# A change to a kernel

A Trainium2 kernel in raw Bass for eight cores. Each change is traced through the code before it is run; then its result is given, and at the end why.

## The inputs

From the reference program:

~~~python
D_MODEL = 1024
BATCH = 8
SEQ = 2048
DEPTH = 2
DEC_BATCH = 128
DEC_SEQ = 8
PAST_LEN = 16384
PAGE_SIZE = 128
MIX = D_MODEL
W_A = MIX // 4
W_B = MIX // 4
W_C = MIX // 4
W_D = MIX - W_A - W_B - W_C
K_A = 3
H_B = 4
DV = W_B // H_B
DK = DV // 2
GATE_RANK = 16
GATE_TAU = 16.0
GLA_CHUNK = 16
K_C = 31
H_D = 4
D_CHUNK = 128
D_FF = 4 * D_MODEL
ALPHA = (2 * DEPTH) ** 0.25
BETA = (8 * DEPTH) ** -0.25
LN_EPS = 1e-5
SEG = (3 * W_A, H_B * DK, H_B * DK, W_B, W_B, GATE_RANK, 2 * W_C, 2 * W_D)
IN_COLS = int(sum(SEG))
SPLIT_AT = tuple(int(s) for s in np.cumsum(SEG)[:-1])
kernel_name = 'hymba_style_conv_gla_conformer_gmlp_step'
def setup_inputs(seed: int = 0) -> dict:
    key = jax.random.key(seed)
    ks = jax.random.split(key, 32)
    def nrm(k, shape, s):
        return jax.random.normal(k, shape, jnp.float32) * s
    return {
        'x_prompt': nrm(ks[0], (BATCH, SEQ, D_MODEL), 1.0),
        'x_sample': nrm(ks[1], (DEC_BATCH, DEC_SEQ, D_MODEL), 1.0),
        'state_conv_a': nrm(ks[2], (DEPTH, DEC_BATCH, K_A - 1, W_A), 1.0),
        'state_gla': nrm(ks[3], (DEPTH, DEC_BATCH, H_B, DK, DV), 0.5),
        'state_conv_c': nrm(ks[4], (DEPTH, DEC_BATCH, K_C - 1, W_C), 0.5),
        'w_in': nrm(ks[5], (DEPTH, D_MODEL, IN_COLS), D_MODEL ** -0.5),
        'a_conv_w': nrm(ks[6], (DEPTH, K_A, W_A), K_A ** -0.5),
        'b_gate_w2': nrm(ks[7], (DEPTH, GATE_RANK, H_B * DK), GATE_RANK ** -0.5),
        'b_gate_b': nrm(ks[8], (DEPTH, H_B * DK), 0.01),
        'b_norm_g': 1.0 + nrm(ks[9], (DEPTH, W_B), 0.01),
        'c_conv_w': nrm(ks[10], (DEPTH, K_C, W_C), K_C ** -0.5),
        'c_conv_b': nrm(ks[11], (DEPTH, W_C), 0.01),
        'c_ln_g': 1.0 + nrm(ks[12], (DEPTH, W_C), 0.01),
        'c_ln_b': nrm(ks[13], (DEPTH, W_C), 0.01),
        'd_ln_g': 1.0 + nrm(ks[14], (DEPTH, W_D), 0.01),
        'd_ln_b': nrm(ks[15], (DEPTH, W_D), 0.01),
        'd_ws': nrm(ks[16], (DEPTH, H_D, D_CHUNK, D_CHUNK), D_CHUNK ** -0.5),
        'd_bs': 1.0 + nrm(ks[17], (DEPTH, H_D, D_CHUNK), 0.01),
        'w_out': nrm(ks[18], (DEPTH, MIX, D_MODEL), BETA * MIX ** -0.5),
        'ln1_g': 1.0 + nrm(ks[19], (DEPTH, D_MODEL), 0.01),
        'ln1_b': nrm(ks[20], (DEPTH, D_MODEL), 0.01),
        'w_ff1': nrm(ks[21], (DEPTH, D_MODEL, D_FF), D_MODEL ** -0.5),
        'w_ff2': nrm(ks[22], (DEPTH, D_FF, D_MODEL), BETA * D_FF ** -0.5),
        'ln2_g': 1.0 + nrm(ks[23], (DEPTH, D_MODEL), 0.01),
        'ln2_b': nrm(ks[24], (DEPTH, D_MODEL), 0.01),
    }
~~~

## The kernel

This version passes the check below. Parts that the changes do not touch are left out, as marked.

~~~python
import numpy as np
import ml_dtypes
from contextlib import ExitStack
import concourse.bass as bass
import concourse.mybir as mybir
from concourse.bass_utils import run_bass_kernel_spmd
F32 = mybir.dt.float32
BF16 = mybir.dt.bfloat16
ALU = mybir.AluOpType
AF = mybir.ActivationFunctionType
AX = mybir.AxisListType
DEPTH = 2
ALPHA = float((2 * DEPTH) ** 0.25)
EPS = 1e-5
NCV = 77
NSB = 4
SMP = 2
NBLK = NSB * DEPTH
NACC = 9
WCOLS = 4224
ON_DVE = (1, 3, 5)
MT = [(1024, 1552), (512, 1024), (0, 512), (1552, 2064), (2064, 2576)]
def layer(k):
    return k // NSB
def has_sample(k):
    return k % NSB == SMP
def is_last(k):
    return k % NSB == NSB - 1
def nchunks(k):
    return 5 if has_sample(k) else 4
def toks(k):
    return [(0, 512, "p")] + ([(512, 128, "s")] if has_sample(k) else [])
def pairs(k):
    return [(0, 2), (2, 2)] + ([(4, 1)] if has_sample(k) else [])
def gid(k, c):
    return 16 if c == 4 else (k % NSB) * 4 + c
def acc_seq(k, c):
    return 4 * k + sum(1 for q in range(k) if has_sample(q)) + c
MORDER = [0, 1, 2, 4, 3]
PLAIN = list(range(2, 18))
AHEAD = [2, 3, 6, 4, 5, 7, 10, 8, 9, 11, 14, 12, 13, 15, 16, 17]
def ff_tiles(k):
    return PLAIN if has_sample(k) else AHEAD
FRING = [("m", 0, ti) for ti in MORDER[2:]] + [("f", k, j) for k in range(NBLK) for j in ff_tiles(k)]
MRING = [("m", 0, 0), ("m", 0, 1), ("f", 0, 0), ("f", 0, 1)]
for _k in range(1, NBLK):
    MRING += [("m", _k, ti) for ti in MORDER] + [("f", _k, 0), ("f", _k, 1)]
PLACE = {t: ("fr", i) for i, t in enumerate(FRING)}
PLACE.update({t: ("mr", i) for i, t in enumerate(MRING)})
DEPTH_OF = {"fr": 3, "mr": 2}
def tile_before(tile):
    ring, i = PLACE[tile]
    j = i - DEPTH_OF[ring]
    return None if j < 0 else (FRING if ring == "fr" else MRING)[j]
def tile_after(tile):
    ring, i = PLACE[tile]
    lst = FRING if ring == "fr" else MRING
    j = i + DEPTH_OF[ring]
    return lst[j] if j < len(lst) else None
def image_of(tile):
    kind, k, j = tile
    return layer(k) * 23 + (j if kind == "m" else 5 + j)
def last_use(tile):
    kind, k, j = tile
    if kind == "m":
        t = len(toks(k)) - 1
        return {0: ("g", k, 1, t), 1: ("k", k, t), 2: ("ab", k, 1, t), 3: ("ca", k, 1, t), 4: ("du", k, 1, t)}[j]
    if j < 2:
        return ("op", k, nchunks(k) - 1, j)
    q, r = divmod(j - 2, 4)
    if r < 2:
        return ("up", k, q, r * 4 + 3, len(toks(k)) - 1)
    return ("dn", k, q, r - 2, nchunks(k) - 1)
def first_stage(tile):
    kind, k, j = tile
    if kind == "m":
        return {0: ("lr", k), 1: ("ah", k, 0), 2: ("ac", k, 0), 3: ("cg", k, 0), 4: ("dv", k, 0)}[j]
    if j < 2:
        return ("op", k, 0, j)
    q, r = divmod(j - 2, 4)
    return ("up", k, q, r * 4) if r < 2 else ("dn", k, q, r - 2, 0)
def last_stage(tile):
    kind, k, j = tile
    if kind == "m":
        return {0: ("g", k, 1), 1: ("k", k), 2: ("ab", k, 1), 3: ("ca", k, 1), 4: ("du", k, 1)}[j]
    if j < 2:
        return ("op", k, nchunks(k) - 1, j)
    q, r = divmod(j - 2, 4)
    return ("up", k, q, r * 4 + 3) if r < 2 else ("dn", k, q, r - 2, nchunks(k) - 1)
PE_US = {"turn": 0.45, "lr": 1.73, "v": 1.75, "gate": 0.87, "g": 1.73, "ah": 1.73, "q": 1.73, "k": 1.73, "ktr": 0.25,
         "ac": 1.73, "ab": 1.73, "aconv": 0.65, "sc": 0.25, "ds": 0.11, "go": 0.25, "gt": 0.25, "cg": 1.73, "ca": 1.73,
         "cconv": 6.7, "csum": 0.87, "dv": 1.75, "du": 1.73, "sp": 0.45, "op": 1.73, "tr": 0.45, "up": 1.73, "dn": 1.73,
         "sg": 0.5, "sd": 0.25, "si": 0.15}
def us_of(stage):
    t = PE_US.get(stage[0], 0.0)
    if has_sample(stage[1]) and stage[0] in ("lr", "g", "ah", "q", "k", "ac", "ab", "cg", "ca", "du", "up"):
        t *= 1.25
    if stage[0] == "cconv" and stage[2] == 1:
        t = 1.8
    return t
def room_of(stage):
    if stage[0] in ("pause", "cpad"):
        return 4.0 if stage[0] == "pause" else 3.0
    if stage[0] in ("sd", "sg"):
        return 2.0
    if stage[0] == "turn":
        return 3.5
    return max(us_of(stage), 0.7) if us_of(stage) else 0.0
def mixer_stages(k):
    s = has_sample(k)
    out = []
    if s:
        out += [("aload", k)]
    n = nchunks(k)
    if k < 2:
        out += [("pause", k), ("x0", k, 0)]
        for c in range(n):
            out += ([("x0", k, c + 1)] if c + 1 < n else []) + [("turn", k, c)]
    else:
        for c in range(n):
            out += ([("pause", k)] if c == 0 else []) + [("turn", k, c)] + ([("xr", k, c + 2)] if c + 2 < n else [])
    if k % NSB == 0:
        out += [("mcon", k), ("dw", k)]
    out += [("lr", k), ("v", k, 0), ("gate", k), ("v", k, 1)]
    if s:
        out += [("v", k, 2)]
    out += [("g", k, 0), ("scan", k), ("g", k, 1), ("ah", k, 0), ("ah", k, 1), ("q", k), ("k", k)] + ([("ahist", k)] if s else [])
    out += [("ac", k, 0), ("kmask", k), ("ac", k, 1), ("ktr", k), ("ab", k, 0), ("ab", k, 1), ("sc", k, 0), ("ds", k, 0), ("aconv", k, 0), ("aconv", k, 1)]
    if s or is_last(k):
        out += [("aout", k)]
    out += [("sc", k, 1), ("ds", k, 1), ("dv", k, 0), ("go", k, 0)] + ([("dw2", k)] if k % NSB == 0 else [])
    out += [("sc", k, 2), ("ds", k, 2), ("dv", k, 1), ("go", k, 1), ("gn", k, 0), ("sc", k, 3), ("ds", k, 3)]
    if s:
        out += [("s0", k), ("dv", k, 2)]
    out += [("dn1", k), ("du", k, 0), ("du", k, 1), ("gnb", k, 0), ("go", k, 2), ("dn2", k), ("gt", k, 0), ("go", k, 3), ("gn", k, 1)]
    if is_last(k):
        out += [("gout", k)]
    if s:
        out += [("sp", k, 0), ("sp", k, 1), ("sp", k, 2), ("sc", k, 4), ("gnb", k, 1), ("gt", k, 1), ("sgm", k, 0), ("sgm", k, 1)]
        for r in range(4):
            out += [("sg", k, r)] + ([("sgm", k, r + 2)] if r < 2 else [])
        out += [("si", k), ("gn", k, 2), ("cpad", k), ("gnb", k, 2), ("gt", k, 2), ("sdm", k, 0), ("sdm", k, 1)]
        for r in range(4):
            out += [("sd", k, r)] + ([("sdm", k, r + 2)] if r < 2 else [])
        out += [("sout", k), ("cload", k), ("cg", k, 0), ("cg", k, 1), ("ca", k, 0), ("ca", k, 1), ("cst", k)]
    else:
        out += [("cg", k, 0), ("sp", k, 0), ("cg", k, 1), ("sp", k, 1), ("gnb", k, 1), ("ca", k, 0), ("gt", k, 1), ("ca", k, 1)]
    for t in range(len(toks(k))):
        out += [("cconv", k, t, 0), ("cconv", k, t, 1), ("csum", k, t), ("cn", k, t)]
    if s or is_last(k):
        out += [("cout", k)]
    return out
def op_stages(k):
    return [("op", k, c, ch) for c in range(nchunks(k)) for ch in range(2)]
def up_stages(k, q):
    return [("up", k, q, hc) for hc in range(8)]
def dn_stages(k, q):
    return [("dn", k, q, ch, c) for ch in range(2) for c in range(nchunks(k))]
def weave(fs, ms):
    total, mtotal = sum(us_of(x) for x in fs), sum(room_of(x) for x in ms)
    out, done, mdone, prev, j = [], 0.0, 0.0, 0.0, 0
    for x in fs:
        out.append(x)
        done += us_of(x)
        while j < len(ms):
            room = room_of(ms[j])
            if mdone - (0.0 if room else 0.7 * prev) > mtotal * min(1.0, 1.05 * done / total):
                break
            out.append(ms[j])
            mdone += room
            prev = room or prev
            j += 1
    return out + ms[j:]
def mix(xs, ys, first):
    out = xs[:first]
    rest = xs[first:]
    for i in range(max(len(rest), len(ys))):
        out += ys[i:i + 1] + rest[i:i + 1]
    return out
def spread(xs, ys, lead, step):
    out, j, at = [], 0, lead
    for i, x in enumerate(xs):
        out.append(x)
        while j < len(ys) and i + 1 >= at:
            out.append(ys[j])
            j += 1
            at += step
    return out + ys[j:]
def ff_parts(k):
    if has_sample(k):
        return [x for q in range(3) for x in up_stages(k, q) + dn_stages(k, q)], up_stages(k, 3), dn_stages(k, 3)
    u = [up_stages(k, q)[h:h + 4] for q in range(4) for h in (0, 4)]
    d = [dn_stages(k, q) for q in range(4)]
    return u[0] + u[1] + u[2] + d[0] + u[3] + u[4] + d[1] + u[5] + u[6] + d[2], u[7], d[3]
def tail_stages(k):
    _, ups, dn = ff_parts(k)
    if k + 1 == NBLK:
        return ups + dn
    n = nchunks(k + 1)
    return spread(ups, op_stages(k + 1), 1, 0.5) + spread(dn, [("tr", k + 1, c) for c in range(n)], len(dn) - n - 1, 1)
def all_stages():
    first = op_stages(0) + [("tr", 0, c) for c in range(nchunks(0))]
    turns = [x for x in mixer_stages(1) if x[0] in ("pause", "x0", "turn")]
    rest = [x for x in mixer_stages(1) if x not in turns]
    fs = ff_parts(0)[0]
    out = mixer_stages(0) + spread(first[:8], turns, 1, 0.4) + weave(first[8:] + fs[:20], rest) + fs[20:] + tail_stages(0)
    for k in range(1, NBLK):
        fs = ff_parts(k)[0]
        out += (weave(fs, mixer_stages(k + 1)) if k + 1 < NBLK else fs) + tail_stages(k)
    return out
def with_followers(stages):
    todo, out, now = [], [], 0.0
    def later(us, *stage):
        todo.append((now + us, len(out) + len(todo), stage))
    later(0.0, "ln", 0, 0)
    later(0.0, "ln", 0, 1)
    for c in range(min(NACC, len(CHUNKS))):
        later(0.0 if c < 4 else 20.0, "al", *CHUNKS[c])
    for i, j in enumerate([0, 1] + ff_tiles(0)):
        later(8.0 * i, "wy", 0, j)
    for s in stages:
        while todo and min(todo)[0] <= now:
            x = min(todo)
            todo.remove(x)
            out.append(x[2])
        due = []
        if s[0] == "tr":
            due = [("n0", s[1], 0, s[2]), ("n1", s[1], s[2]), ("n1b", s[1], s[2]), ("nc", s[1], s[2])]
        elif s[0] in ("x0", "op") and acc_seq(s[1], s[2]) >= NACC:
            k, c = CHUNKS[acc_seq(s[1], s[2]) - NACC]
            due = [("n0", k, 1, c), ("n2", k, c), ("n2b", k, c)]
        for x in sorted(todo):
            if x[2] in due:
                todo.remove(x)
                out.append(x[2])
        out.append(s)
        now += us_of(s)
        k = s[1]
        if s[0] == "op" and s[3]:
            later(0.9, "n0", k, 0, s[2])
            later(2.0, "n1", k, s[2])
            later(4.5, "n1b", k, s[2])
            if s[2] < 2:
                later(4.6, "nc", k, s[2])
        elif s[0] == "dn" and s[2] == 3 and s[3]:
            c = s[4]
            later(0.9, "n0", k, 1, c)
            later(2.0, "n2", k, c)
            later(4.5, "n2b", k, c)
            later(7.0, "st", k, c)
            a = acc_seq(k, c) + NACC
            if a < len(CHUNKS):
                later(11.0, "al", *CHUNKS[a])
            if c == nchunks(k) - 1 and k == NSB - 1:
                later(9.0, "ln", k + 1, 1)
        if s[0] == "tr" and s[2] + 2 < nchunks(k):
            later(0.0, "nc", k, s[2] + 2)
        if s[0] == "tr" and s[2] >= nchunks(k) - 2 and 1 <= k < NBLK - 1:
            later(0.0, "xr", k + 1, s[2] - nchunks(k) + 2)
        if s[0] == "tr" and s[2] == nchunks(k) - 1 and k == NSB - 1:
            later(1.0, "ln", k + 1, 0)
    while todo:
        x = min(todo)
        todo.remove(x)
        out.append(x[2])
    return out
def with_transfers(stages):
    first, last = {}, {}
    for t in PLACE:
        first.setdefault(first_stage(t), []).append(t)
        last.setdefault(last_stage(t), []).append(t)
    out = [("wl", t[1], t) for t in [("m", 0, 0), ("m", 0, 1)] + FRING[:3]]
    for s in stages:
        for t in first.get(s, ()):
            if t[0] == "m" and t[1] == 0:
                out.append(("ws", 0, t))
        out.append(s)
        for t in last.get(s, ()):
            if tile_after(t):
                out.append(("wl", tile_after(t)[1], tile_after(t)))
        if s[0] == "dn" and 0 < s[1] < NSB and s[4] == 1:
            i = (s[1] - 1) * 8 + s[2] * 2 + s[3]
            if i < 23:
                out.append(("wx", s[1], i))
    return out
CHUNKS = [(k, c) for k in range(NBLK) for c in range(nchunks(k))]
STAGES = with_transfers(with_followers(all_stages()))
ROWS = [({"x0": "turn", "xr": "turn", "nc": "tr"}[s[0]],) + s[1:] for s in STAGES if s[0] in ("x0", "xr", "nc")]
ROW_SEQ = {s: i for i, s in enumerate(ROWS)}
class Tally:
    def __init__(self, known=None):
        self.known = known
        self.now = {}
        self.mark = {}
        self.where = {}
        self.turn = {}
    def up(self, name, key, by, value=None):
        assert (name, key) not in self.mark, (name, key)
        self.now[name] = self.mark[name, key] = value or self.now.get(name, 0) + by
    def at(self, name, key):
        return self.known.mark[name, key] if self.known else 1
class Port:
    def __init__(self, e, sems):
        self.e = e
        self.sems = sems
        self.seen = {}
    def wait_ge(self, name, value):
        if self.seen.get(name, 0) < value:
            self.e.wait_ge(self.sems(name), value)
            self.seen[name] = value
class Buf:
    def __init__(self, t, pstride, off, n):
        self.t = t
        self.pstride = pstride
        self.off = off
        self.n = n
    def ap(self, off, dims, parts=128, p0=0):
        return bass.AP(self.t, p0 * self.pstride + self.off + off, [[self.pstride, parts]] + [list(d) for d in dims])
    def c(self, c0, n, parts=128, p0=0):
        return self.ap(c0, [[1, n]], parts, p0)
    def sub(self, lo, n):
        return Buf(self.t, self.pstride, self.off + lo, n)
class Region:
    def __init__(self, t, size):
        self.h = {BF16: t, F32: t.bitcast(F32)}
        self.size = size
        self.top = 0
    def at(self, top):
        self.top = top
        return self
    def take(self, n, dt):
        esz = 4 if dt == F32 else 2
        b0 = (self.top + 63) // 64 * 64
        self.top = b0 + n * esz
        assert self.top <= self.size, ("region", self.top, self.size)
        return Buf(self.h[dt], self.size // esz, b0 // esz, n)
class Scratch:
    def __init__(self, r1, r2, k):
        s = has_sample(k)
        self.NT = NT = 640 if s else 512
        NCH = NT // 128
# ... lines 342 to 373 left out
        LC = self.LC = 30 + 512 + (16 * 38 if s else 0)
# ... lines 375 to 392 left out
        LA = self.LA = 2 + 512 + (160 if s else 0)
# ... lines 394 to 408 left out
def DAP(t, off, dims):
    return bass.AP(t, off, [list(d) for d in dims])
def write_program(tally):
    nc = bass.Bass("TRN2", target_bir_lowering=False)
    def din(name, shape, dt=F32):
        return nc.dram_tensor(name, shape, dt, kind="ExternalInput")
    def dout(name, shape):
        return nc.dram_tensor(name, shape, F32, kind="ExternalOutput")
    def dint(name, shape, dt):
        return nc.dram_tensor(name, shape, dt, kind="Internal")
# ... lines 419 to 448 left out
    with st:
        made = {}
        def sems(name):
            if name not in made:
                made[name] = st.enter_context(nc.semaphore(name))
            return made[name]
        def up(name, *key):
            tally.up(name, key, 1)
            return sems(name), 1
        def up16(name, *key):
            tally.up(name, key, 16)
            return sems(name), 16
        def at(name, *key):
            return name, tally.at(name, key)
        def mk(name, n, dt):
            return Buf(st.enter_context(nc.sbuf_tensor("s_" + name, [128, n], dt)), n, 0, n)
        NTX = 640
# ... lines 466 to 496 left out
        r1 = Region(st.enter_context(nc.sbuf_tensor("scr1", [128, R1 // 2], BF16)), R1)
        r2 = Region(st.enter_context(nc.sbuf_tensor("scr2", [128, R2 // 2], BF16)), R2)
        scr = [Scratch(r1, r2, k) for k in range(NBLK)]
        pst = st.enter_context(nc.psum_tensor("pst", [128, 4096], F32))
# ... lines 501 to 503 left out
        POOLS = {"M": (0, 3), "G": (3, 1), "F": (4, 4)}
        taken = {p: 0 for p in POOLS}
        def take(pe, *key):
            pool = {"up": "F", "dn": "F", "go": "G"}.get(key[0], "M")
            b0, n = POOLS[pool]
            i, b = taken[pool] // n, b0 + taken[pool] % n
            taken[pool] += 1
            if i:
                pe.wait_ge("free%d" % b, i)
            tally.where[key], tally.turn[key] = b, i + 1
            return bank_b[b] if key[0] in ("turn", "ktr", "gt", "tr") else bank_f[b]
        def full(*key):
            return up("full%d" % tally.where[key], *key)
        def bank_no(*key):
            return (tally.known or tally).where.get(key, 0)
        def bank(*key):
            return (bank_b if key[0] in ("turn", "ktr", "gt", "tr") else bank_f)[bank_no(*key)]
        def got(*key):
            return at("full%d" % bank_no(*key), *key)
        def free(*key):
            name = "free%d" % bank_no(*key)
            tally.up(name, key, 1, tally.turn[key])
            return sems(name), 1
        def read(*key):
            return at("free%d" % bank_no(*key), *key)
        def mixed(k):
            return got("op", k, nchunks(k) - 1, 1)
        def slot_of(tile):
            r, i = PLACE[tile]
            d = DEPTH_OF[r]
            return "%s%d" % (r, i % d), ring[r][i % d]
        def landed(tile):
            return at(("c" if tile[:2] == ("m", 0) else "") + slot_of(tile)[0], tile)
        def wbuf(tile):
            return slot_of(tile)[1]
        def wcols(tile):
            if tile[0] == "m":
                return MT[tile[2]][1] - MT[tile[2]][0]
            return 512
        def wsrc(l, tile):
            kind, _, j = tile
            if kind == "m":
                c0, c1 = MT[j]
                return DAP(win_d, l * 1024 * 2576 + c0, [[2576, 128], [128 * 2576, 8], [1, c1 - c0]])
            if j < 2:
                return DAP(wout_d, l * 1024 * 1024 + 512 * j, [[1024, 128], [128 * 1024, 8], [1, 512]])
            q, r = divmod(j - 2, 4)
            if r < 2:
                return DAP(wff1_d, l * 1024 * 4096 + 512 * (2 * q + r), [[4096, 128], [128 * 4096, 8], [1, 512]])
            return DAP(wff2_d, l * 4096 * 1024 + q * 1024 * 1024 + (r - 2) * 512, [[1024, 128], [128 * 1024, 8], [1, 512]])
        def wimg(tile):
            n = wcols(tile)
            return DAP(wc_d, image_of(tile) * 128 * WCOLS, [[WCOLS, 128], [1, 8 * n]])
        def acc(k, c):
            return accr[acc_seq(k, c) % NACC]
        def hidden(k, q, hc, t0, n):
            h = 8 * q + hc
            return hbuf.c((h % 8) * NTX + t0, n) if has_sample(k) else hbuf.c((h % 12) * 512 + t0, n)
        def stat(k, w, c):
            return fst.sub((w * 5 + c) * 16, 16)
        def xin(k, c):
            return rows[ROW_SEQ["turn", k, c] % 2]
        def castb(k, c):
            return rows[ROW_SEQ["tr", k, c] % 2]
        def cv(l, col):
            return cvec.c(l * NCV + col, 1)
        def tview(buf, base, n, kind):
            return buf.ap(base, [[1, n]]) if kind == "p" else buf.ap(base, [[8, 16], [1, 8]])
        def cview(buf, j, L, H, n, kind, shift=0):
            return buf.ap(j * L + shift, [[1, n]]) if kind == "p" else buf.ap(j * L + H + 512 + shift, [[H + 8, 16], [1, 8]])
        def tensor(pe):
            def mms(out, pieces, start=True, stop=True, **kw):
                for i, (lhsT, rhs) in enumerate(pieces):
                    ins = pe.e.matmul(out, lhsT, rhs, start=start and i == 0, stop=stop and i == len(pieces) - 1, **kw)
                return ins
            def project(stage, k, tile, c0, cn, *key):
                n = wcols(tile)
                w = wbuf(tile)
                for t, (t0, tn, kind) in enumerate(toks(k)):
                    b = take(pe, stage, k, *key, t)
                    pe.wait_ge(*landed(tile))
                    for c in range(t0 // 128, (t0 + tn) // 128):
                        pe.wait_ge(*read("turn", k, c))
                    mms(b.c(0, tn, parts=cn), [(w.ap(kc * n + c0, [[1, cn]]), xbM.c(kc * NTX + t0, tn)) for kc in range(8)]
                        ).then_inc(*full(stage, k, *key, t))
            def project_rows(stage, k, tile, c0, p):
                n = wcols(tile)
                w = wbuf(tile)
                c, m = pairs(k)[p]
                b = take(pe, stage, k, p)
                pe.wait_ge(*landed(tile))
                for i in range(m):
                    pe.wait_ge(*read("turn", k, c + i))
                    ins = mms(b.c(i * 256, 256), [(xbM.c(kc * NTX + (c + i) * 128, 128), w.ap(kc * n + c0, [[1, 256]])) for kc in range(8)])
                ins.then_inc(*full(stage, k, p))
            for stage, k, *a in STAGES:
                l, s = layer(k), scr[k]
                NT, XS = s.NT, NTX
                if stage == "turn":
# ... lines 603 to 608 left out
                    else:
                        pe.wait_ge(*at("xrow%d" % (ROW_SEQ["turn", k, c] % 2), k, c))
                    for fc in range(8):
                        ins = pe.e.transpose(b.c(fc * 128, 128), xin(k, c).c(fc * 128, 128), identb.c(0, 128))
                    ins.then_inc(*full("turn", k, c))
                elif stage == "lr":
                    project("lr", k, ("m", k, 0), 512, 16)
# ... lines 616 to 746 left out
                elif stage == "cconv":
# ... lines 748 to 754 left out
                    mms(tview(b, 0, tn, kind), [(diagC.c((j * 31 + i) * 128, 128), cview(s.gCb, j, s.LC, 30, tn, kind, i)) for i in range(31)]
                        ).then_inc(*full("cconv", k, t, j))
                elif stage == "csum":
                    t, = a
# ... lines 759 to 785 left out
                elif stage == "op":
                    c, ch = a
                    b = take(pe, "op", k, c, ch)
                    w = wbuf(("f", k, ch))
                    pe.wait_ge(*landed(("f", k, ch)))
                    t = 0 if c < 4 else 1
                    for j in range(2):
# ... lines 793 to 795 left out
                    pe.wait_ge(*at("yd", k, c // 2))
                    mms(b.c(0, 512), [(ymix.c(kc * XS + c * 128, 128), w.c(kc * 512, 512)) for kc in range(8)]).then_inc(*full("op", k, c, ch))
                elif stage == "tr":
                    c, = a
                    b = take(pe, "tr", k, c)
                    pe.wait_ge(*at("castb", k, c))
                    for fc in range(8):
                        ins = pe.e.transpose(b.c(fc * 128, 128), castb(k, c).c(fc * 128, 128), identb.c(0, 128))
                    ins.then_inc(*full("tr", k, c))
                elif stage == "up":
                    q, hc = a
                    w = wbuf(("f", k, 2 + 4 * q + hc // 4))
                    pe.wait_ge(*landed(("f", k, 2 + 4 * q + hc // 4)))
                    for t, (t0, tn, kind) in enumerate(toks(k)):
                        b = take(pe, "up", k, q, hc, t)
                        for c in range(t0 // 128, (t0 + tn) // 128):
                            pe.wait_ge(*read("tr", k, c))
                        mms(b.c(0, tn), [(w.c(kc * 512 + (hc % 4) * 128, 128), xbF.c(kc * NTX + t0, tn)) for kc in range(8)]
                            ).then_inc(*full("up", k, q, hc, t))
                elif stage == "dn":
                    q, ch, c = a
                    b = take(pe, "dn", k, q, ch, c)
                    w = wbuf(("f", k, 4 + 4 * q + ch))
                    pe.wait_ge(*landed(("f", k, 4 + 4 * q + ch)))
                    for hc in range(8):
                        pe.wait_ge(*at("hid_v" if hc in ON_DVE else "hid_a", k, q, hc, 0 if c < 4 else 1))
                        ins = pe.e.matmul(b.c(0, 512), hidden(k, q, hc, c * 128, 128), w.c(hc * 512, 512), start=hc == 0, stop=hc == 7)
                    ins.then_inc(*full("dn", k, q, ch, c))
        def scalar(act):
            act.e.dma_start(out=cmask.c(0, 768), in_=cmask_d.ap()).then_inc(*up16("consts"))
# ... lines 826 to 830 left out
            hid = [[], []]
            def square_sums(k, w, c, ch):
                a = acc(k, c).sub(ch * 512, 512)
                act.wait_ge(*(read("dn", k, 3, ch, c) if w else read("op", k, c, ch)))
                if squared:
                    act.wait_ge(*at("sq", *squared[-1]))
                squared.append((k, w, c, ch))
                act.e.activation(junk.c(0, 512), a.c(0, 512), AF.Square, accum_out=stat(k, w, c).c(2 + ch, 1)).then_inc(*up("sq", k, w, c, ch))
            for stage, k, *a in STAGES:
                l, s = layer(k), scr[k]
                NT, XS = s.NT, NTX
                if stage == "x0":
                    c, = a
                    act.wait_ge(*at("acl%d" % (acc_seq(k, c) % NACC), k, c))
                    if ROW_SEQ["turn", k, c] >= 2:
                        act.wait_ge(*got(*ROWS[ROW_SEQ["turn", k, c] - 2]))
                    act.e.activation(xin(k, c).c(0, 512), acc(k, c).c(0, 512), AF.Copy).then_inc(*up("x0a", k, c))
                elif stage == "turn" and a[0] % 2 == 0:
                    c, = a
                    act.wait_ge(*got("turn", k, c))
                    act.e.activation(xbM.ap(c * 128, [[NTX, 8], [1, 128]]), bank("turn", k, c).ap(0, [[128, 8], [1, 128]]), AF.Copy
                                     ).then_inc(*free("turn", k, c))
                elif stage == "lr":
                    if k:
# ... lines 855 to 863 left out
                elif stage == "gate":
# ... lines 865 to 869 left out
                    for t, (t0, tn, kind) in enumerate(toks(k)):
                        act.wait_ge(*read("gate", k, t))
                        act.e.activation(s.B3.c(t0, tn), s.B3.c(t0, tn), AF.Ln, bias=1.0, scale=1.0).then_inc(*up("ln", k, t))
                elif stage == "scan":
                    for t, (t0, tn, kind) in enumerate(toks(k)):
# ... lines 875 to 883 left out
                elif stage in ("ah", "ab"):
                    j, = a
                    if stage == "ah" and j == 0 and k:
                        act.wait_ge(*at("yd", k - 1, len(pairs(k - 1)) - 1))
                    for t, (t0, tn, kind) in enumerate(toks(k)):
                        act.wait_ge(*got(stage, k, j, t))
# ... lines 890 to 936 left out
                elif stage == "dv":
                    p, = a
                    c, m = pairs(k)[p]
                    for j in range(2):
                        act.wait_ge(*read("aconv", k, j, len(toks(k)) - 1))
                    for w in ([0] if is_last(k) else []) + ([1] if has_sample(k) else []):
                        act.wait_ge(*at("aout%d" % w, k))
# ... lines 944 to 964 left out
                elif stage == "cconv":
                    t, j = a
                    tn = toks(k)[t][1]
                    act.wait_ge(*got("cconv", k, t, j))
                    act.wait_ge(*read("ca", k, 1, len(toks(k)) - 1))
                    if t:
                        act.wait_ge(*at("yc", k, t - 1, 1))
                    act.e.activation(s.cv32.c(j * 512, tn), bank("cconv", k, t, j).c(0, tn), AF.Identity, bias=cv(l, 71 + j), scale=1.0
                                     ).then_inc(*free("cconv", k, t, j))
                    act.wait_ge(*read("cconv", k, t, j))
                    act.e.activation(s.csq.c(j * 512, tn), s.cv32.c(j * 512, tn), AF.Square).then_inc(*up("csq", k, t, j))
                elif stage == "cn":
# ... lines 977 to 1003 left out
                elif stage == "nc":
                    c, = a
                    act.wait_ge(*got(*ROWS[ROW_SEQ["tr", k, c] - 2]))
                    act.wait_ge(*at("nx", k, 0, c))
                    act.e.activation(castb(k, c).c(0, 1024), acc(k, c).c(0, 1024), AF.Copy).then_inc(*up("castb", k, c))
                elif stage == "tr" and a[0] % 2 == 0:
                    c, = a
                    act.wait_ge(*got("tr", k, c))
                    act.e.activation(xbF.ap(c * 128, [[NTX, 8], [1, 128]]), bank("tr", k, c).ap(0, [[128, 8], [1, 128]]), AF.Copy
                                     ).then_inc(*free("tr", k, c))
                elif stage == "up":
                    q, hc = a
# ... lines 1016 to 1027 left out
        def vector(dve):
# ... lines 1029 to 1040 left out
            def norm_sums(k, w, c):
                f = stat(k, w, c)
                dve.wait_ge(*(read("dn", k, 3, 1, c) if w else read("op", k, c, 1)))
                dve.e.tensor_scalar(f.c(12, 1), f.c(0, 1), f.c(1, 1), 1.0 / 1024.0, ALU.add, ALU.mult).then_inc(*up("nm", k, w, c))
                dve.wait_ge(*at("sq", k, w, c, 1))
                dve.e.tensor_scalar(f.c(15, 1), f.c(2, 1), f.c(3, 1), 1.0 / 1024.0, ALU.add, ALU.mult).then_inc(*up("nq", k, w, c))
                dve.wait_ge(*at("nm", k, w, c))
                dve.e.tensor_scalar(f.c(13, 1), f.c(12, 1), f.c(12, 1), EPS, ALU.mult, ALU.subtract).then_inc(*up("ne", k, w, c))
                dve.wait_ge(*at("ne", k, w, c))
                dve.wait_ge(*at("nq", k, w, c))
                dve.e.tensor_tensor(f.c(13, 1), f.c(15, 1), f.c(13, 1), ALU.subtract).then_inc(*up("nv", k, w, c))
            def norm_rows(k, w, c):
                f, x, g = stat(k, w, c), acc(k, c), lngs[w]
                dve.wait_ge(*at("lng%d" % w, layer(k)))
                dve.wait_ge(*at("nv", k, w, c))
                dve.e.scalar_tensor_tensor(x.c(0, 1024), x.c(0, 1024), f.c(12, 1), g.c(0, 1024), ALU.subtract, ALU.mult).then_inc(*up("nb", k, w, c))
                dve.wait_ge(*at("nb", k, w, c))
                dve.wait_ge(*at("nr", k, w, c))
                dve.e.scalar_tensor_tensor(x.c(0, 1024), x.c(0, 1024), f.c(14, 1), g.c(1024, 1024), ALU.mult, ALU.add).then_inc(*up("nx", k, w, c))
            for stage, k, *a in STAGES:
                l, s = layer(k), scr[k]
                NT, XS = s.NT, NTX
                if stage == "x0":
                    c, = a
                    dve.wait_ge(*at("acl%d" % (acc_seq(k, c) % NACC), k, c))
                    if ROW_SEQ["turn", k, c] >= 2:
                        dve.wait_ge(*got(*ROWS[ROW_SEQ["turn", k, c] - 2]))
                    dve.e.tensor_copy(xin(k, c).c(512, 512), acc(k, c).c(512, 512)).then_inc(*up("x0v", k, c))
                elif stage == "mcon":
# ... lines 1070 to 1084 left out
                elif stage == "turn" and a[0] % 2:
                    c, = a
                    dve.wait_ge(*got("turn", k, c))
                    dve.e.tensor_copy(xbM.ap(c * 128, [[NTX, 8], [1, 128]]), bank("turn", k, c).ap(0, [[128, 8], [1, 128]])).then_inc(*free("turn", k, c))
                elif stage == "v":
                    p, = a
# ... lines 1091 to 1096 left out
                elif stage == "scan":
                    for t, (t0, tn, kind) in enumerate(toks(k)):
                        dve.wait_ge(*at("ln", k, t))
                        for c in range(t0 // 128, (t0 + tn) // 128):
                            ins = dve.e.tensor_tensor_scan(s.B4.c(c * 128, 128), (onesb if c < 4 else rmask).c(0, 128), s.B3.c(c * 128, 128), 0.0,
# ... lines 1102 to 1127 left out
                elif stage == "ac":
                    j, = a
                    if k % NSB:
                        dve.wait_ge(*at("stA", k - 1, j))
                    dve.wait_ge(*read("ah", k, j, 0))
                    dve.e.tensor_copy(s.gAb.c(j * s.LA, 2), stA.c((l * 2 + j) * 2, 2)).then_inc(*up("gAh", k, j))
                    for t, (t0, tn, kind) in enumerate(toks(k)):
                        dve.wait_ge(*got("ac", k, j, t))
                        dve.wait_ge(*read("ah", k, j, t))
                        pb = bank("ac", k, j, t)
                        h = s.ac32.sub(j * NT + t0, tn)
# ... lines 1139 to 1299 left out
                elif stage == "cconv":
                    t, j = a
                    tn = toks(k)[t][1]
                    dve.wait_ge(*read("cconv", k, t, j))
                    dve.wait_ge(*read("ca", k, 1, len(toks(k)) - 1))
                    dve.e.tensor_copy(s.cb16.c(j * 512, tn), s.cv32.c(j * 512, tn)).then_inc(*up("cb16", k, t, j))
                elif stage == "cn":
# ... lines 1307 to 1322 left out
                elif stage == "op":
                    c, ch = a
                    x = acc(k, c).sub(ch * 512, 512)
                    dve.wait_ge(*at("acl%d" % (acc_seq(k, c) % NACC), k, c))
                    dve.wait_ge(*got("op", k, c, ch))
                    dve.e.scalar_tensor_tensor(x.c(0, 512), x.c(0, 512), ALPHA, bank("op", k, c, ch).c(0, 512), ALU.mult, ALU.add,
                                               accum_out=stat(k, 0, c).c(ch, 1)).then_inc(*free("op", k, c, ch))
                elif stage in ("n1", "n2"):
                    norm_sums(k, int(stage == "n2"), *a)
                elif stage in ("n1b", "n2b"):
                    norm_rows(k, int(stage == "n2b"), *a)
                elif stage == "tr" and a[0] % 2:
                    c, = a
                    dve.wait_ge(*got("tr", k, c))
                    dve.e.tensor_copy(xbF.ap(c * 128, [[NTX, 8], [1, 128]]), bank("tr", k, c).ap(0, [[128, 8], [1, 128]])).then_inc(*free("tr", k, c))
                elif stage == "up" and a[1] in ON_DVE:
                    q, hc = a
# ... lines 1340 to 1343 left out
                elif stage == "dn":
                    q, ch, c = a
                    x = acc(k, c).sub(ch * 512, 512)
                    dve.wait_ge(*(read("dn", k, q - 1, ch, c) if q else at("castb", k, c)))
                    dve.wait_ge(*got("dn", k, q, ch, c))
                    if q < 3:
                        ins = dve.e.scalar_tensor_tensor(x.c(0, 512), x.c(0, 512), 1.0 if q else ALPHA, bank("dn", k, q, ch, c).c(0, 512), ALU.mult, ALU.add)
                    else:
                        ins = dve.e.scalar_tensor_tensor(x.c(0, 512), x.c(0, 512), 1.0, bank("dn", k, q, ch, c).c(0, 512), ALU.mult, ALU.add,
                                                         accum_out=stat(k, 1, c).c(ch, 1))
                    ins.then_inc(*free("dn", k, q, ch, c))
        def gpsimd(pool):
            pool.wait_ge(*at("nh"))
            for stage, k, *a in STAGES:
                s = scr[k]
                if stage == "wl" and k == 0 and a[0][0] == "m":
                    tile, = a
                    n, name = wcols(tile), slot_of(tile)[0]
                    pool.e.dma_start(out=wbuf(tile).ap(0, [[n, 8], [1, n]]), in_=wsrc(0, tile)).then_inc(*up16("c" + name, tile))
                elif stage == "xr":
                    c, = a
                    i = ROW_SEQ["turn", k, c]
                    pool.wait_ge(*got(*ROWS[i - 2]))
                    if layer(k):
                        x = [x for x in CHUNKS if gid(*x) == gid(k, c)][0]
                        pool.wait_ge(*at("acs%d" % (acc_seq(*x) % NACC), *x))
                        src = DAP(x2_d, gid(k, c) * 128 * 1024, [[1024, 128], [1, 1024]])
                    else:
                        src = xs_d.ap() if c == 4 else DAP(xp_d, gid(k, c) * 128 * 1024, [[1024, 128], [1, 1024]])
                    pool.e.dma_start(out=xin(k, c).c(0, 1024), in_=src).then_inc(*up16("xrow%d" % (i % 2), k, c))
                elif stage == "wy":
                    j, = a
                    pool.e.dma_start(out=DAP(wc_d, (5 + j) * 128 * WCOLS, [[WCOLS, 128], [512, 8], [1, 512]]), in_=wsrc(0, ("f", 0, j))
                                     ).then_inc(*up16("wx%d" % (5 + j), 0))
                elif stage == "wx":
                    i, = a
                    tile = ("m", 4, i) if i < 5 else ("f", 4, i - 5)
                    n = wcols(tile)
                    pool.wait_ge(*got("dn", k, i % 8 // 2, i % 2, 1))
                    pool.e.dma_start(out=DAP(wc_d, (23 + i) * 128 * WCOLS, [[WCOLS, 128], [n, 8], [1, n]]), in_=wsrc(1, tile)).then_inc(*up16("wx%d" % i, 1))
                elif stage == "dw":
                    l = layer(k)
                    if l:
                        pool.wait_ge(*at("yd", k - 1, len(pairs(k - 1)) - 1))
                    pool.e.dma_start(out=wsT.ap(0, [[128, 8], [1, 128]]), in_=DAP(dwst_d, l * 8 * 128 * 128, [[128, 128], [128 * 128, 8], [1, 128]])
                                     ).then_inc(*up16("dwst", l))
                elif stage == "gn":
                    p, = a
                    m = pairs(k)[p][1]
                    pool.wait_ge(*at("gvar", k, p))
                    pool.e.tensor_tensor(s.ss.c(16 * p + 8, m * 4), s.ss.c(16 * p, m * 4), cNH.c(0, m * 4), ALU.pow).then_inc(*up("grs", k, p))
                elif stage == "dn1":
                    n = nchunks(k)
                    pool.wait_ge(*at("dvar", k))
                    pool.e.tensor_tensor(s.rsd.c(0, n), s.rsd.c(n, n), cNH.c(0, n), ALU.pow).then_inc(*up("drs", k))
                elif stage in ("n1", "n2"):
                    c, = a
                    w = int(stage == "n2")
                    f = stat(k, w, c)
                    pool.wait_ge(*at("nv", k, w, c))
                    pool.e.tensor_tensor(f.c(14, 1), f.c(13, 1), cNH.c(0, 1), ALU.pow).then_inc(*up("nr", k, w, c))
        def sync(sp):
            for stage, k, *a in STAGES:
                l, s = layer(k), scr[k]
                if stage == "al":
                    c, = a
                    n = acc_seq(k, c)
                    name = "%d" % (n % NACC)
                    if n >= NACC:
                        sp.wait_ge(*at("acs" + name, *CHUNKS[n - NACC]))
                    if l:
                        kk = [x for x in CHUNKS if gid(*x) == gid(k, c)][0]
                        sp.wait_ge(*at("acs%d" % (acc_seq(*kk) % NACC), *kk))
                        src = DAP(x2_d, gid(k, c) * 128 * 1024, [[1024, 128], [1, 1024]])
                    else:
# ... lines 1419 to 1424 left out
                elif stage == "dw":
                    if l:
                        sp.wait_ge(*at("yd", k - 1, len(pairs(k - 1)) - 1))
                    sp.e.dma_start(out=dlng.c(0, 512), in_=DAP(dln_d, l * 512, [[0, 128], [1, 512]])).then_inc(*up16("dconst", l, 0))
                    sp.e.dma_start(out=dbias.ap(0, [[128, 4], [1, 128]]), in_=DAP(dbt_d, l * 4 * 128 * 128, [[128, 128], [128 * 128, 4], [1, 128]])
# ... lines 1430 to 1454 left out
                elif stage == "aload":
                    sp.wait_ge(*at("yd", k - 1, len(pairs(k - 1)) - 1))
                    sp.e.dma_start(out=s.stast.ap(0, [[1, 256]], parts=32), in_=DAP(sta_d, l * 32 * 256, [[256, 32], [1, 256]])).then_inc(*up16("sta", k))
                elif stage == "aout":
# ... lines 1459 to 1507 left out
            for name in ["acs%d" % i for i in range(NACC)] + ["aout0", "aout1", "ngp", "ngs", "ncp", "ncs", "nvs"]:
                sp.wait_ge(name, (tally.known or tally).now[name])
        with nc.Block() as block:
            block.tensor(lambda e: tensor(Port(e, sems)))
# ... lines 1512 to 1516 left out
def build_program():
    tally = Tally()
    write_program(tally)
    return write_program(Tally(tally))
# ... lines 1521 to 1535 left out
    def fm(v, nchunk):
        return np.asarray(v, np.float32).reshape(nchunk, 128).T
# ... lines 1538 to 1554 left out
def _dbt(inp):
    bs = np.asarray(inp["d_bs"], np.float32)
    out = np.zeros((2, 2, 2, 128, 128), np.float32)
    for l in range(2):
        for j in range(2):
            for gg in range(2):
                out[l, 0, j, 64 * gg:64 * gg + 64, :] = bs[l, 2 * j + gg][None, :]
                out[l, 1, j, 64 * gg:64 * gg + 64, :] = np.tile(bs[l, 2 * j + gg, :8], 16)[None, :]
    return np.ascontiguousarray(out.reshape(8, 128, 128))
def _dwst(inp):
    ws = np.asarray(inp["d_ws"], np.float32)
    out = np.zeros((2, 2, 4, 128, 128), np.float32)
    out[:, 0] = ws.transpose(0, 1, 3, 2)
    blk = ws[:, :, :8, :8].transpose(0, 1, 3, 2)
    for q in range(16):
        out[:, 1, :, 8 * q:8 * q + 8, 8 * q:8 * q + 8] = blk
    return np.ascontiguousarray(out.reshape(16, 128, 128))
_NC_CACHE = {}
# ... lines 1573 to 1594 left out
def kernel(**inp):
# ... lines 1596 to 1601 left out
    R = res.results
# ... lines 1603 to 1614 left out
~~~

## The check

Each version is built for the chip and then run in the instruction-level simulator with its race detector on. The run must end, and the outputs must be finite and agree with the reference within bounds. A version can fail by a data race, a semaphore race, a deadlock, NaN or inf, wrong values, a read of memory that it has not written, or a refusal by the build. The simulator fills memory that was never written with NaN and refuses most reads of bytes that still belong to an earlier tile. The race detector takes semaphore waits and drains, with what follows from them, as order. Queue order serves between TensorE's matmuls and transposes, except in the row-tile case below; on another engine it does not order a compute instruction's write after an earlier compute instruction's read, whatever the distance. It also counts as data races, when nothing orders them, two engines on one PSUM bank and 32-partition quadrant, reads included; two matmuls from different row tiles of one tiling mode into one bank and quadrant; and two Pool instructions in which different Q7 cores both read or both write the same 16 partitions, the cores being counted from each operand's start partition. A wait on an engine's compute instruction covers its earlier compute instructions. Most reads of SBUF or PSUM bytes last written under another tensor's name are refused, padding included.

## Change 1, to the kernel above

~~~diff
--- before.py
+++ after.py
@@ -42,9 +42,10 @@
 def ff_tiles(k):
     return PLAIN if has_sample(k) else AHEAD
 FRING = [("m", 0, ti) for ti in MORDER[2:]] + [("f", k, j) for k in range(NBLK) for j in ff_tiles(k)]
-MRING = [("m", 0, 0), ("m", 0, 1), ("f", 0, 0), ("f", 0, 1)]
-for _k in range(1, NBLK):
-    MRING += [("m", _k, ti) for ti in MORDER] + [("f", _k, 0), ("f", _k, 1)]
+MRING = [("m", 0, 0), ("m", 0, 1), ("f", 0, 0), ("f", 0, 1)] + [("m", 1, ti) for ti in MORDER]
+for _k in range(2, NBLK + 1):
+    _m = [("m", _k, ti) for ti in MORDER] if _k < NBLK else []
+    MRING += _m[:1] + [("f", _k - 1, 0), ("f", _k - 1, 1)] + _m[1:]
 PLACE = {t: ("fr", i) for i, t in enumerate(FRING)}
 PLACE.update({t: ("mr", i) for i, t in enumerate(MRING)})
 DEPTH_OF = {"fr": 3, "mr": 2}
@@ -120,7 +121,7 @@
         for c in range(n):
             out += ([("pause", k)] if c == 0 else []) + [("turn", k, c)] + ([("xr", k, c + 2)] if c + 2 < n else [])
     if k % NSB == 0:
-        out += [("mcon", k), ("dw", k)]
+        out += [("mcon", k)] + ([("dw", k)] if k else [])
     out += [("lr", k), ("v", k, 0), ("gate", k), ("v", k, 1)]
     if s:
         out += [("v", k, 2)]
@@ -151,7 +152,7 @@
         out += [("cout", k)]
     return out
 def op_stages(k):
-    return [("op", k, c, ch) for c in range(nchunks(k)) for ch in range(2)]
+    return [("op", k, c, ch) for ch in range(2) for c in range(nchunks(k))]
 def up_stages(k, q):
     return [("up", k, q, hc) for hc in range(8)]
 def dn_stages(k, q):
@@ -192,32 +193,44 @@
     u = [up_stages(k, q)[h:h + 4] for q in range(4) for h in (0, 4)]
     d = [dn_stages(k, q) for q in range(4)]
     return u[0] + u[1] + u[2] + d[0] + u[3] + u[4] + d[1] + u[5] + u[6] + d[2], u[7], d[3]
-def tail_stages(k):
-    _, ups, dn = ff_parts(k)
-    if k + 1 == NBLK:
-        return ups + dn
-    n = nchunks(k + 1)
-    return spread(ups, op_stages(k + 1), 1, 0.5) + spread(dn, [("tr", k + 1, c) for c in range(n)], len(dn) - n - 1, 1)
 def all_stages():
-    first = op_stages(0) + [("tr", 0, c) for c in range(nchunks(0))]
-    turns = [x for x in mixer_stages(1) if x[0] in ("pause", "x0", "turn")]
-    rest = [x for x in mixer_stages(1) if x not in turns]
-    fs = ff_parts(0)[0]
-    out = mixer_stages(0) + spread(first[:8], turns, 1, 0.4) + weave(first[8:] + fs[:20], rest) + fs[20:] + tail_stages(0)
-    for k in range(1, NBLK):
-        fs = ff_parts(k)[0]
-        out += (weave(fs, mixer_stages(k + 1)) if k + 1 < NBLK else fs) + tail_stages(k)
+    fs, ups, dn = ff_parts(0)
+    m0, m1 = mixer_stages(0), mixer_stages(1)
+    turns = [x for x in m1 if x[0] in ("x0", "turn")]
+    i = m0.index(("cconv", 0, 0, 0))
+    out = m0[:i] + spread(m0[i:], turns, 1, 0.4) + op_stages(0)
+    out += weave([("tr", 0, c) for c in range(nchunks(0))] + fs[:20], [x for x in m1 if x not in turns])
+    for k in range(NBLK):
+        if k:
+            fs, ups, dn = ff_parts(k)
+        else:
+            fs = fs[20:]
+        ms = []
+        if k + 2 < NBLK:
+            ms = mixer_stages(k + 2)
+            i = ms.index(("ah", k + 2, 0))
+            ms = ms[:i] + op_stages(k + 1) + ms[i:]
+        elif k + 1 < NBLK:
+            ms = [("pause", k), ("pause", k)] + op_stages(k + 1)
+        out += weave(fs, ms) + ups
+        n = nchunks(k + 1) if k + 1 < NBLK else 0
+        out += spread(dn, [("tr", k + 1, c) for c in range(n)], len(dn) - n - 1, 1)
     return out
 def with_followers(stages):
     todo, out, now = [], [], 0.0
     def later(us, *stage):
         todo.append((now + us, len(out) + len(todo), stage))
-    later(0.0, "ln", 0, 0)
-    later(0.0, "ln", 0, 1)
-    for c in range(min(NACC, len(CHUNKS))):
-        later(0.0 if c < 4 else 20.0, "al", *CHUNKS[c])
+    later(0.0, "dw", 0)
+    for c in range(4):
+        later(0.0, "al", 0, c)
+    for t in [("m", 0, 0), ("m", 0, 1)] + FRING[:3]:
+        later(0.0, "ws", 0, t)
+    for c in range(4, NACC):
+        later(20.0, "al", *CHUNKS[c])
+    later(40.0, "ln", 0, 0)
+    later(90.0, "ln", 0, 1)
     for i, j in enumerate([0, 1] + ff_tiles(0)):
-        later(8.0 * i, "wy", 0, j)
+        later(8.0 * i if i < 2 else 16.0 + 11.0 * (i - 2), "wy", 0, j)
     for s in stages:
         while todo and min(todo)[0] <= now:
             x = min(todo)
@@ -240,7 +253,7 @@
             later(0.9, "n0", k, 0, s[2])
             later(2.0, "n1", k, s[2])
             later(4.5, "n1b", k, s[2])
-            if s[2] < 2:
+            if s[2] < 2 and not k:
                 later(4.6, "nc", k, s[2])
         elif s[0] == "dn" and s[2] == 3 and s[3]:
             c = s[4]
@@ -253,12 +266,15 @@
                 later(11.0, "al", *CHUNKS[a])
             if c == nchunks(k) - 1 and k == NSB - 1:
                 later(9.0, "ln", k + 1, 1)
+        if s == ("up", k, 3, 7) and k + 1 < NBLK:
+            later(0.0, "nc", k + 1, 0)
+            later(0.1, "nc", k + 1, 1)
         if s[0] == "tr" and s[2] + 2 < nchunks(k):
             later(0.0, "nc", k, s[2] + 2)
-        if s[0] == "tr" and s[2] >= nchunks(k) - 2 and 1 <= k < NBLK - 1:
-            later(0.0, "xr", k + 1, s[2] - nchunks(k) + 2)
-        if s[0] == "tr" and s[2] == nchunks(k) - 1 and k == NSB - 1:
-            later(1.0, "ln", k + 1, 0)
+        if s[0] == "tr" and s[2] >= nchunks(k) - 2 and k + 2 < NBLK:
+            later(0.0, "xr", k + 2, s[2] - nchunks(k) + 2)
+        if s == ("op", NSB - 1, nchunks(NSB - 1) - 1, 1):
+            later(12.0, "ln", NSB, 0)
     while todo:
         x = min(todo)
         todo.remove(x)
@@ -269,20 +285,28 @@
     for t in PLACE:
         first.setdefault(first_stage(t), []).append(t)
         last.setdefault(last_stage(t), []).append(t)
-    out = [("wl", t[1], t) for t in [("m", 0, 0), ("m", 0, 1)] + FRING[:3]]
+    use, now = {}, 0.0
     for s in stages:
         for t in first.get(s, ()):
-            if t[0] == "m" and t[1] == 0:
-                out.append(("ws", 0, t))
+            use[t] = now
+        now += us_of(s)
+    out, todo, now = [("wl", t[1], t) for t in [("m", 0, 0), ("m", 0, 1)] + FRING[:3]], [], 0.0
+    for s in stages:
+        while todo and min(todo)[0] <= now:
+            todo.sort()
+            t = todo.pop(0)[1]
+            out.append(("wl", t[1], t))
         out.append(s)
+        now += us_of(s)
         for t in last.get(s, ()):
             if tile_after(t):
-                out.append(("wl", tile_after(t)[1], tile_after(t)))
-        if s[0] == "dn" and 0 < s[1] < NSB and s[4] == 1:
-            i = (s[1] - 1) * 8 + s[2] * 2 + s[3]
+                todo.append((max(now, use[tile_after(t)] - 16.0), tile_after(t)))
+        if s[0] == "dn" and 0 < s[1] < NSB and s[2:] in CASTS_AT:
+            i = (s[1] - 1) * 8 + CASTS_AT.index(s[2:])
             if i < 23:
                 out.append(("wx", s[1], i))
     return out
+CASTS_AT = [(0, 0, 3), (0, 1, 1), (0, 1, 3), (1, 0, 1), (1, 0, 3), (1, 1, 1), (1, 1, 3), (2, 0, 1)]
 CHUNKS = [(k, c) for k in range(NBLK) for c in range(nchunks(k))]
 STAGES = with_transfers(with_followers(all_stages()))
 ROWS = [({"x0": "turn", "xr": "turn", "nc": "tr"}[s[0]],) + s[1:] for s in STAGES if s[0] in ("x0", "xr", "nc")]
@@ -1379,7 +1403,7 @@
                     i, = a
                     tile = ("m", 4, i) if i < 5 else ("f", 4, i - 5)
                     n = wcols(tile)
-                    pool.wait_ge(*got("dn", k, i % 8 // 2, i % 2, 1))
+                    pool.wait_ge(*got("dn", k, *CASTS_AT[i % 8]))
                     pool.e.dma_start(out=DAP(wc_d, (23 + i) * 128 * WCOLS, [[WCOLS, 128], [n, 8], [1, n]]), in_=wsrc(1, tile)).then_inc(*up16("wx%d" % i, 1))
                 elif stage == "dw":
                     l = layer(k)
~~~

### Trace

1. The hunks, in order.
- `MRING`: tile ("m",k,0), then the two op tiles of block k-1, then the other four tiles of k (slots mr0, mr1).
- `mixer_stages`: ("dw",0) leaves block 0.
- `op_stages`: ch becomes the outer loop.
- `all_stages`: mixer k+2 is woven into the feed-forward of k, with op(k+1) inserted before ("ah",k+2,0). Turns of block 1 go beside cconv(0).
- `with_followers`: new times for dw, ws, ln, wy; `nc` after ("up",k,3,7); `xr` for k+2; a new `ln` trigger.
- `with_transfers`: `wl` is delayed to 16 us before use; `CASTS_AT` picks the `wx` points, and Pool's `wx` wait follows it.

2. Ring order. PE use from block 2 on: lr/v/g use ("m",2,0); op(1) uses ("f",1,0), then ("f",1,1); ah/q/k tile 1, ac/ab tile 2, dv/du tile 4, cg/ca tile 3. `MRING` gives m2.0, f1.0, f1.1, m2.1, m2.2, m2.4, m2.3. At depth 2, f1.0 replaces m1.3 (last use ca(1)); f1.1 replaces m2.0 (last use ("g",2,1), before op(1)); m2.1 replaces f1.0, whose last use is ("op",1,n-1,0). With ch outer that stage really ends f1.0, and all ch=1 stages remain for f1.1. With the old order f1.0 would have stayed live longer. Start: m0.0, m0.1, f0.0, f0.1, then m1, and op(0) precedes m1's lr. End: _k=8 gives f7.0, f7.1 alone. Every trip agrees.

3. Can a delayed `wl` miss its tile, or be lost at the loop end? The threshold is `max(now, use[tile_after(t)] - 16.0)`; `use` is summed over the same list in the same order, so it is never above `use`. Pops happen before `out.append(s)`, so each wl stands before its first stage and after the previous tile's last use. Every first stage exists for k=0..7: mixers 0, 1 and k+2 for k=0..5. `todo.sort()` compares (time, tile) with tiles of a string and two ints, which is legal.

4. Row ring (rows[0], rows[1]). A fill of row i waits on the transpose of `ROWS[i - 2]`. Rows 0-3: x0(0). Rows 4-7: x0(1), in the spread cconv0, x0_0, cconv1, x0_1, turn0, csum, x0_2, turn1, x0_3, cn, turn2, turn3. x0_3 (row 7) waits for turn(1,1), already listed. Rows 8, 9: nc(0,0), nc(0,1); rows 10, 11 follow tr(0,0), tr(0,1); xr(2,0), xr(2,1) follow tr(0,2), tr(0,3) as rows 12, 13. xr(2,2..4) follow turns as rows 14-16. nc(1,0), nc(1,1), rows 17, 18, come after up(0,3,7), when the weave has emitted all of mixer 2.
A sample trip: nc(2,4) follows tr(2,2), xr(4,0) follows tr(2,3), xr(4,1) follows tr(2,4). Each fill stands after the transpose two rows back. For k=6 there is no mixer 8, and `k + 2 < NBLK` stops xr. PE uses the rows in the same order.

5. Does nc(k+1,0) come before its n1b on DVE? Worst case k=6: `ms` is two pauses and op(7). After op(7,0,1) come three more ch=1 ops (5.2 us) and the sample block's eight ups (about 17 us); n1b is due at 4.5 us. For non-sample k, four ups alone are 6.9 us. Chunks 2 and 3 are forced by `due` at tr. Closed by ACT's `wait_ge(*at("nx", k, 0, c))`.

6. PE banks in the new turn spread. cconv0, cconv1 and turn0 take three M banks in rotation; csum takes cconv0's and waits for its free. turn2 waits on turn0's free or csum's, depending on how many takes csum makes; cn stands before turn2 in either case. PSUM reuse stays behind `pe.wait_ge("free%d" % b, i)`.
xbM: block 0's last projection, ca, precedes cconv on PE, so the evacuations of turn(1,c), waiting on `got("turn", ...)`, follow those reads.

7. Accumulators, NACC=9. op(k+1) now writes acc while block k is live: 4+5=9 slots at worst. op(2): n=8..12; n=9..12 need stores of n=0..3, block 0. op(3): 13..16 need 4..7, block 1. op(5): 21..24 need 12..15, blocks 2 and 3. op(6): 25..29 need 16..20, blocks 3 and 4. op(7): 30..33 need 21..24, block 5. All of these blocks' dn stages stand before the feed-forward of k. `al` comes 11 us after the last dn, while op(k+1) starts tens of us into the weave, so SP does not reach a wl that depends on it first. DVE also waits on acl.
x0(1) reads acc(1) on ACT and DVE; DVE's op(1) writes it after `got("op", ...)`, and PE had waited for x0 at the turn. Ordered.

8. `stat(k, w, c)` has no k in its address. Does op(k+1) overwrite a live value of block k? tr(k) forces n1b(k), and tr(k) precedes op(k+1). DVE waited for nm, nq, nb and nr of k inside `norm_sums`/`norm_rows`. ACT's squares of k+1 wait on `read("op", ...)`, and Pool's pow on nv of k+1; both are later DVE instructions, and such a wait covers the earlier nx reads of column 14. Closed.

9. Casts. `s[2:]` is (q,ch,c), matching `CASTS_AT`; i=(k-1)*8+idx, so `CASTS_AT[i % 8]` is the same dn. Trips: k=1 gives i=0..7, k=2 8..15, k=3 16..22. m4 (i=0..4) is used in the feed-forward of 2, f4.0/f4.1 (5, 6) in that of 3, f4.2.. (7..) in that of 4. All come later. `wx%d` is incremented twice for i>=5; the second waits on a dn of block 1 or later, which follows all of block 0's landed tiles and hence SP's layer-0 waits. No ambiguous wait is visible.
wy: i=17 at 181 us, while the final FF tiles are used well after mixers 0, 1 and 2; the first, f0.2, is issued at 16 us. No inversion.

10. Early dw, ws. Pool starts with five wl, then dw(0), which has no wait for l=0. ws waits only for these landed tiles. Initial `later` calls have distinct counters, so mixed tuples are never compared. ln(4,0) comes 12 us after the final op(3), n1b(3,3) at 4.5 us; its own wait is left out.

11. Layer-1 input: xr(4) needs stores of block 0, xr(5) of 1, xr(6) of 2, xr(7) of 3; each is stored a feed-forward earlier. The acs increment nine later (n=9 after n=0) follows dn(2,3), and turn(4,0) precedes that on PE.

12. op(k+1) reads it while on PE mixer k+2 has run only turn, lr, v, gate, g. Could a wait on `mixed(k+1)` sit in one of those evacuations? PE would then come round to an M bank that is not freed and never finish op, a deadlock. The waits under "lr" (`if k:`) and in v/g are left out. Printed evidence: ACT at ah waits for yd(k-1), which would be redundant had ACT already waited for `mixed(k - 1)`, since op waits for all yd. No printed line places it before ah, and insertion before ah puts the op matmuls ahead of any wait at or after it. Scratch reuse by lr/g likewise rests on unseen waits.

13. Weighing. Ring order, rows, accumulators, statistics and casts all close on printed lines. The riskiest access is mixer k+2 running ahead of op(k+1) over shared scratch and ymix; the op stages before ("ah",k+2,0) and the yd wait there close what is printed. Should it fail, the likeliest form is a deadlock on an early `mixed` wait, then a race. The forecast is a pass.

Verdict before the run: it passes the check (chance of passing: 70 in 100).

### Result

The version deadlocked.

~~~text
DeadlockException: Deadlock detected!
simulate(): machine quiescent with 5 timeline(s) still parked — deadlock:
  Core 0: PE waits for ACT, ACT waits for DVE, DVE waits for PE.
  Core 0: PE is stuck at I-625 (EventSemaphore, just before kernel.py:827): castb (Sem130) is 1 and must be >= 3. ACT I-11302 (Activation, kernel.py:1032) would add 1, but comes 1 instruction after I-11301, where ACT is stuck; 32 more instructions would add to it.
  Core 0: ACT is stuck at I-11301 (EventSemaphore, just before kernel.py:1032): nx (Sem180) is 2 and must be >= 3. DVE I-14180 (TensorScalarPtr, kernel.py:1083) would add 1, but comes 6 instructions after I-14174, where DVE is stuck; 65 more instructions would add to it.
  Core 0: DVE is stuck at I-14174 (EventSemaphore, just before kernel.py:1361): full1 (Sem104) is 19 and must be >= 20. PE I-633 (Matmult, kernel.py:827) would add 1, but comes 8 instructions after I-625, where PE is stuck; 169 more instructions would add to it.
  Core 0: SP is stuck at I-17980 (EventSemaphore, just before kernel.py:1467): full0 (Sem103) is 20 and must be >= 23. PE I-652 (Matmult, kernel.py:827) would add 1, but comes 27 instructions after I-625, where PE is stuck; 169 more instructions would add to it.
  Core 0: PL is stuck at I-17633 (EventSemaphore, just before kernel.py:1397): full1 (Sem104) is 19 and must be >= 20. PE I-633 (Matmult, kernel.py:827) would add 1, but comes 8 instructions after I-625, where PE is stuck; 169 more instructions would add to it.
~~~

## Trying a fix

PE waits in tr(0,1) for `castb` 3, ACT in nc(0,2) for `nx` 3, and DVE in tr(0,1) for `full1` 20, ahead of n1b(0,2). Let T be the end of op(0,1,1). nc(0,1) is due at T+4.6. The new `op_stages` leaves only two ops (3.46) and tr(0,0) (0.45) before nc(0,2) is queued at T+3.91, so nc(0,2) overtakes nc(0,1); n1b(0,2) is due at T+6.23. Step 4's row order, nc(0,1) as row 9, is therefore wrong. Reordering the casts alone could still put nc(0,2) ahead of its norm and of mixer work. A repair must list the norms of chunks c to c+2 and the casts of c and c+1 before tr(c). `due` supplies both for every block; casts of later blocks already follow their norms.

~~~diff
--- before.py
+++ after.py
@@ -239,5 +239,6 @@
         due = []
         if s[0] == "tr":
-            due = [("n0", s[1], 0, s[2]), ("n1", s[1], s[2]), ("n1b", s[1], s[2]), ("nc", s[1], s[2])]
+            due = [x for c in range(s[2], s[2] + 3) for x in (("n0", s[1], 0, c), ("n1", s[1], c), ("n1b", s[1], c))]
+            due += [("nc", s[1], s[2]), ("nc", s[1], s[2] + 1)]
         elif s[0] in ("x0", "op") and acc_seq(s[1], s[2]) >= NACC:
             k, c = CHUNKS[acc_seq(s[1], s[2]) - NACC]
~~~

Before tr(0,0) now stand the norms of chunks 0, 1 and 2 and both first casts, in order of time. nc(0,2) follows tr(0,0), and nc(0,3) follows tr(0,1), so rows 8 to 11 hold chunks 0 to 3 and xr(2,0) takes row 12. All ops of block 0 precede these norms. Entries beyond the last chunk match nothing. The remaining risk is a fault hidden behind this early stop, in left-out waits around shared scratch, `ymix` or the weight loads. Chance of passing: 66 in 100.

The patched version passed the check.

The run confirms the order of the norms and casts; the patched version was not run on a chip. The patch cures the fault and keeps the change's stage order. It gives up the timed delay past tr(0,0) of n1b(0,1), n1(0,2), n1b(0,2) and `nc`(0,1). The norm part and the cast part were not tested apart. The forecast's "All ops of block 0 precede these norms" is false: n0(0,0), due at T-0.83, is popped before op(0,2,1). "A repair must list the norms of chunks c to c+2" before tr(c) is too strong: to break the reported cycle, n1b(0,2) need only stand before tr(0,1) on DVE.

## Why change 1 failed

`STAGES` fixes the order in which each engine meets its waits. On an in-order engine, a wait must not stand ahead of work that its own producer needs first. The rule comes from the code and the message. Before the change, ch was the inner loop in `op_stages`: op(0,1,1) ended four ops before the first tr, so `nc`(0,1) was out before `nc`(0,2) was queued. A chip would hang too: the Trainium skill calls ACT and DVE strict FIFO and names unsatisfiable semaphore waits a cause of hangs.

The trace in hindsight. Step 5 went wrong. It timed only blocks whose `nc` follows ("up",k,3,7), then wrote "Chunks 2 and 3 are forced by `due` at tr" and closed on ACT's nx wait. That wait is an edge of the cycle, and `due` matched only `s[2]`, so it would force chunk 2's n1b at tr(0,2), one transpose too late. Block 0, the one block where `not k` keeps the 4.6 us timer, was never timed.

Step 4 is false as well: "Rows 8, 9: nc(0,0), nc(0,1)". In the failing version they are nc(0,0) and nc(0,2), and nc(0,1) is row 10. So "Each fill stands after the transpose two rows back" and "PE uses the rows in the same order" fail too: nc(0,3), row 11, is listed before tr(0,2), which reads row 9, and PE reads row 10 before row 9. Adding 1.73 per op and 0.45 per tr in `with_followers` would have shown it. Step 13's claim that rows "close on printed lines" falls with them.

Step 12's possible deadlock on `mixed` is not this one: the patched version keeps op(k+1) before ("ah",k+2,0) and passed.

To carry over. When a change reorders or shortens the stages that drive timed followers, list each engine's order by adding the microseconds, for every block whose timers or neighbours differ, here block 0 above all. Check that no in-order engine meets a later chunk's wait ahead of work that the earlier chunk's transpose needs, where what ends that wait can come only after the transpose.
